# Attention stage: GpSimd finishing of the gated output split into a gate-scaling part and a product-and-split part on alternate steps

A Trainium2 kernel in raw Bass, reviewed for correctness before it was run.

## The reference

~~~python
import jax, jax.numpy as jnp
from jax import lax
import numpy as np
D_MODEL = 1024
BATCH = 1
SEQ = 2048
DEPTH = 2
CHUNK = 64
N_MIXERS = 2
N_ATTN_LAYERS = (DEPTH + 1) // 2
N_RNN_LAYERS = DEPTH // 2
ATTN_HEADS = 16
ATTN_HEAD_DIM = D_MODEL // ATTN_HEADS
ATTN_WIDTH = ATTN_HEADS * ATTN_HEAD_DIM
Q_BLOCK = 128
RNN_WIDTH = D_MODEL
RNN_BLOCK_WIDTH = 256
RNN_BLOCKS = RNN_WIDTH // RNN_BLOCK_WIDTH
CONV_WIDTH = 4
LRU_C = 8.0
DEEPNORM_ALPHA = (2.0 * DEPTH) ** 0.25
DEEPNORM_BETA = (8.0 * DEPTH) ** -0.25
LN_EPS = 1e-5
kernel_name = "fox_rglru_deepnorm_hybrid"
def layer_norm(x, g, b):
    xf = x.astype(jnp.float32)
    mu = jnp.mean(xf, axis=-1, keepdims=True)
    var = jnp.mean(jnp.square(xf - mu), axis=-1, keepdims=True)
    y = (xf - mu) * lax.rsqrt(var + LN_EPS) * g.astype(jnp.float32) + b.astype(jnp.float32)
    return y.astype(x.dtype)
def forgetting_attention(x, w_in, b_f, w_out):
    B, S, _ = x.shape
    H, Dh = ATTN_HEADS, ATTN_HEAD_DIM
    proj = jnp.einsum("bsd,de->bse", x, w_in)
    q, k, v, gate = jnp.split(proj[..., :4 * ATTN_WIDTH], 4, axis=-1)
    f_logit = proj[..., 4 * ATTN_WIDTH:].astype(jnp.float32) + b_f.astype(jnp.float32)
    cum = jnp.cumsum(jax.nn.log_sigmoid(f_logit), axis=1).transpose(0, 2, 1)
    def heads(t):
        return t.reshape(B, S, H, Dh).transpose(0, 2, 1, 3)
    q = heads(q) * (Dh ** -0.5)
    k = heads(k)
    v = heads(v)
    outs = []
    for blk in range(S // Q_BLOCK):
        q0 = blk * Q_BLOCK
        q1 = q0 + Q_BLOCK
        s = jnp.einsum("bhqd,bhkd->bhqk", q[:, :, q0:q1], k[:, :, :q1]).astype(jnp.float32)
        s = s + cum[:, :, q0:q1, None] - cum[:, :, None, :q1]
        causal = (q0 + jnp.arange(Q_BLOCK))[:, None] >= jnp.arange(q1)[None, :]
        p = jax.nn.softmax(jnp.where(causal, s, -jnp.inf), axis=-1)
        outs.append(jnp.einsum("bhqk,bhkd->bhqd", p.astype(v.dtype), v[:, :, :q1]))
    o = jnp.concatenate(outs, axis=2).transpose(0, 2, 1, 3).reshape(B, S, ATTN_WIDTH)
    return jnp.einsum("bse,ed->bsd", o * jax.nn.silu(gate), w_out)
def rglru_block(x, w_in, conv_w, conv_b, w_a, b_a, w_i, b_i, lam, w_out):
    B, S, _ = x.shape
    proj = jnp.einsum("bsd,de->bse", x, w_in)
    u, gate = jnp.split(proj, 2, axis=-1)
    u_pad = jnp.pad(u, ((0, 0), (CONV_WIDTH - 1, 0), (0, 0)))
    u = conv_b + sum(u_pad[:, tap:tap + S] * conv_w[tap] for tap in range(CONV_WIDTH))
    ub = u.reshape(B, S, RNN_BLOCKS, RNN_BLOCK_WIDTH)
    r = jax.nn.sigmoid(jnp.einsum("bsnc,ncd->bsnd", ub, w_a).reshape(B, S, RNN_WIDTH) + b_a)
    i = jax.nn.sigmoid(jnp.einsum("bsnc,ncd->bsnd", ub, w_i).reshape(B, S, RNN_WIDTH) + b_i)
    log_a = -LRU_C * r.astype(jnp.float32) * jax.nn.softplus(-lam.astype(jnp.float32))
    a = jnp.exp(log_a)
    bterm = jnp.sqrt(-jnp.expm1(2.0 * log_a)) * (i * u).astype(jnp.float32)
    def combine(left, right):
        a1, b1 = left
        a2, b2 = right
        return a1 * a2, a2 * b1 + b2
    _, h = lax.associative_scan(combine, (a, bterm), axis=1)
    y = h.astype(x.dtype) * jax.nn.silu(gate)
    return jnp.einsum("bse,ed->bsd", y, w_out)
def setup_inputs(seed: int = 0) -> dict:
    key = jax.random.key(seed)
    ks = jax.random.split(key, 16)
    nA, nR = N_ATTN_LAYERS, N_RNN_LAYERS
    f32 = jnp.float32
    x = jax.random.normal(ks[0], (BATCH, SEQ, D_MODEL), f32)
    ln_g = 1.0 + 0.02 * jax.random.normal(ks[1], (DEPTH, D_MODEL), f32)
    ln_b = 0.02 * jax.random.normal(ks[2], (DEPTH, D_MODEL), f32)
    attn_w_in = jax.random.normal(ks[3], (nA, D_MODEL, 4 * ATTN_WIDTH + ATTN_HEADS), f32) * D_MODEL ** -0.5
    attn_b_f = jax.random.uniform(ks[4], (nA, ATTN_HEADS), f32, 1.0, 4.0)
    attn_w_out = jax.random.normal(ks[5], (nA, ATTN_WIDTH, D_MODEL), f32) * (ATTN_WIDTH ** -0.5 * DEEPNORM_BETA)
    rnn_w_in = jax.random.normal(ks[6], (nR, D_MODEL, 2 * RNN_WIDTH), f32) * D_MODEL ** -0.5
    rnn_conv_w = jax.random.normal(ks[7], (nR, CONV_WIDTH, RNN_WIDTH), f32) * CONV_WIDTH ** -0.5
    rnn_conv_b = 0.02 * jax.random.normal(ks[8], (nR, RNN_WIDTH), f32)
    rnn_w_a = jax.random.normal(ks[9], (nR, RNN_BLOCKS, RNN_BLOCK_WIDTH, RNN_BLOCK_WIDTH), f32) * RNN_BLOCK_WIDTH ** -0.5
    rnn_b_a = 0.02 * jax.random.normal(ks[10], (nR, RNN_WIDTH), f32)
    rnn_w_i = jax.random.normal(ks[11], (nR, RNN_BLOCKS, RNN_BLOCK_WIDTH, RNN_BLOCK_WIDTH), f32) * RNN_BLOCK_WIDTH ** -0.5
    rnn_b_i = 0.02 * jax.random.normal(ks[12], (nR, RNN_WIDTH), f32)
    a0 = jax.random.uniform(ks[13], (nR, RNN_WIDTH), f32, 0.9, 0.999)
    rnn_lambda = jnp.log(a0) - jnp.log1p(-a0)
    rnn_w_out = jax.random.normal(ks[14], (nR, RNN_WIDTH, D_MODEL), f32) * (RNN_WIDTH ** -0.5 * DEEPNORM_BETA)
    return {
        "x": x, "ln_g": ln_g, "ln_b": ln_b,
        "attn_w_in": attn_w_in, "attn_b_f": attn_b_f, "attn_w_out": attn_w_out,
        "rnn_w_in": rnn_w_in, "rnn_conv_w": rnn_conv_w, "rnn_conv_b": rnn_conv_b,
        "rnn_w_a": rnn_w_a, "rnn_b_a": rnn_b_a, "rnn_w_i": rnn_w_i, "rnn_b_i": rnn_b_i,
        "rnn_lambda": rnn_lambda, "rnn_w_out": rnn_w_out,
    }
def reference(x, ln_g, ln_b, attn_w_in, attn_b_f, attn_w_out, rnn_w_in, rnn_conv_w,
              rnn_conv_b, rnn_w_a, rnn_b_a, rnn_w_i, rnn_b_i, rnn_lambda, rnn_w_out):
    for layer in range(DEPTH):
        idx = layer // N_MIXERS
        if layer % N_MIXERS == 0:
            h = forgetting_attention(x, attn_w_in[idx], attn_b_f[idx], attn_w_out[idx])
        else:
            h = rglru_block(x, rnn_w_in[idx], rnn_conv_w[idx], rnn_conv_b[idx],
                            rnn_w_a[idx], rnn_b_a[idx], rnn_w_i[idx], rnn_b_i[idx],
                            rnn_lambda[idx], rnn_w_out[idx])
        x = layer_norm(DEEPNORM_ALPHA * x + h, ln_g[layer], ln_b[layer])
    return x
_drawn_inputs = setup_inputs
def setup_inputs(seed=0):
    import zlib
    import numpy as np
    out = dict(_drawn_inputs(seed))
    spreads = {}
    factors = {'rnn_conv_b': 5.87, 'rnn_b_a': 64.0, 'rnn_b_i': 55.859}
    for name, (base, spread) in spreads.items():
        noise = np.random.default_rng([zlib.crc32(name.encode()), seed]).standard_normal(out[name].shape)
        drawn = base * np.exp(spread * noise) if base else spread * noise
        out[name] = __import__('jax').numpy.asarray(drawn.astype(out[name].dtype))
    for name, factor in factors.items():
        out[name] = (out[name] * factor).astype(out[name].dtype)
    return out
~~~

## The kernel before

This version passed the check below.

Parts that the change does not touch are left out, as marked.

~~~python
import itertools
from contextlib import ExitStack
import concourse.bass as bass
from concourse import mybir
P = 128
BANK = 512
ALU = mybir.AluOpType
ACT = mybir.ActivationFunctionType
F32 = mybir.dt.float32
F32R = mybir.dt.float32r
BF16 = mybir.dt.bfloat16
AX_X = mybir.AxisListType.X
HEADS = 16
HEAD_DIM = 64
CONV_WIDTH = 4
LRU_C = 8.0
LN_EPS = 1e-5
ALPHA = (2.0 * 2) ** 0.25
STRIP = 256
MASKED = 1e30
class Alloc:
    def __init__(self, nc, ctx, stage):
        self.nc, self.ctx, self.stage = nc, ctx, stage
    def sb(self, name, shape, dt=F32):
        return self.ctx.enter_context(self.nc.sbuf_tensor(f"{self.stage}_{name}", shape, dt))
    def ps(self, name, shape, dt=F32):
        return self.ctx.enter_context(self.nc.psum_tensor(f"{self.stage}_{name}", shape, dt))
    def sem(self, name):
        return self.nc.alloc_semaphore(f"{self.stage}_{name}")
def raw(ap):
    return ap.bitcast(F32)
HELD = {}
def project(nc, stage, x, w, groups, gate_bias=None, cum=None):
# ... lines 34 to 37 left out
    ident = HELD["ident"] = HELD["memory"].enter_context(nc.sbuf_tensor("ident", [P, P], F32))
    S, D = x.shape
    KC = D // P
    ST = S // P
    NS = S // BANK
    MT = STRIP // P
    TILES = MT * NS
    RING = 4
    EARLY = 2 * TILES
    WARM = 6
    w_v = w.rearrange("(c p) f -> p c f", p=P)
    strips = [(kind, col + j * STRIP, j, dst, g) for g, (kind, col, n, dst) in enumerate(groups) for j in range(n)]
    LAST = len(strips)
# ... lines 51 to 63 left out
    with ExitStack() as ctx:
# ... lines 65 to 110 left out
        def sync(sp, behind):
# ... lines 112 to 125 left out
            def store(t):
# ... lines 127 to 133 left out
                if kind == "split":
                    sp.dma_start(dst[:, j * STRIP + m * P:j * STRIP + (m + 1) * P, c * BANK:(c + 1) * BANK]
                                 .rearrange("t p s -> p t s"), raw(stg[s][:, :, :])).then_inc(stored[s], 16)
                elif kind == "rows":
                    hs = STRIP // HEAD_DIM
                    out = dst[q * 2 * P:(q + 1) * 2 * P, j * hs:(j + 1) * hs, :]
# ... lines 140 to 164 left out
            for strip in range(2, LAST):
                if strip + 1 < LAST:
                    load_strip(strip + 1)
                for q in range(TILES):
                    store(strip * TILES + q)
                    if strip == LAST - 1:
                        behind(q)
        def gpsimd(pool):
            nc.gpsimd.memset(ident[:, :], 0.0).then_inc(ident_ready, 1)
            pool.wait_ge(ident_ready, 1)
            nc.gpsimd.affine_select(out=ident[:, :], in_=ident[:, :], compare_op=ALU.not_equal, fill=1.0, base=0,
                                    pattern=[[-1, P]], channel_multiplier=1).then_inc(ident_ready, 1)
            first = (slice(None), slice(None), slice(0, P))
            pool.wait_ge(w_loaded[0], 16)
            nc.gpsimd.tensor_copy(wh[0][first], wst[first]).then_inc(w_first, 1)
            pool.wait_ge(w_first, 1)
            nc.gpsimd.tensor_tensor(wl[0][first], wst[first], raw(wh[0][first]), ALU.subtract).then_inc(w_first, 1)
            nc.gpsimd.memset(raw(wf[:, :, :, :]), 0.0).then_inc(f_zero, 1)
            for n in range(NS):
                pool.wait_ge(f_dve, 6 * n + 7)
# ... lines 185 to 313 left out
        def vector(dve, behind):
# ... lines 315 to 331 left out
            def take_low(t):
# ... lines 333 to 339 left out
                if scale != 1.0:
                    nc.vector.scalar_tensor_tensor(out=lo, in0=source(kind, s), scalar=scale, in1=raw(hi),
                                                   op0=ALU.mult, op1=ALU.subtract).then_inc(evac_l, 1)
                else:
                    nc.vector.tensor_tensor(lo, source(kind, s), raw(hi), ALU.subtract).then_inc(evac_l, 1)
# ... lines 345 to 351 left out
            def forget_sums(n):
# ... lines 353 to 362 left out
                nc.vector.tensor_copy(f_out[n][0].bitcast(F32R), fcum).then_inc(f_dve, 1)
                nc.vector.tensor_scalar(f_out[n][2].bitcast(F32R), fcum, -1.0, None, ALU.mult).then_inc(f_dve, 1)
                dve.wait_ge(f_dve, 6 * n + 5)
                nc.vector.tensor_tensor(f_out[n][1], fcum, f_out[n][0], ALU.subtract).then_inc(f_dve, 1)
                dve.wait_ge(f_dve, 6 * n + 6)
                nc.vector.tensor_scalar(f_out[n][3], f_out[n][1], -1.0, None, ALU.mult).then_inc(f_dve, 1)
            for t in range(4):
                low(t)
# ... lines 371 to 393 left out
        HELD["project"] = {
            "programs": (sync, gpsimd, tensor, scalar, vector), "last": LAST - 1,
            "products": lambda e: e.wait_ge(products, LAST * TILES),
            "out": lambda e: e.wait_ge(evac_h, LAST * TILES),
# ... lines 398 to 408 left out
def attend(nc, stage, qs, ks, vs, gs, cum, ys):
    pa, ident = HELD.pop("project"), HELD["ident"]
    pa_sync, pa_gpsimd, pa_tensor, pa_scalar, pa_vector = pa["programs"]
    S = qs.shape[2]
    D = qs.shape[1]
    QT = S // P
    GT = QT // 2
    GW = 2 * P
    STEPS = 2 * QT
    GROUPS = 2 * GT
    PAIRS = D // HEAD_DIM // 2
    PB = BANK // P
    n_chunks = [(s % QT) // PB + 1 for s in range(STEPS)]
    first = [sum(n_chunks[:s]) for s in range(STEPS)]
    CH = sum(n_chunks)
    ROWS = 4
    TURN_LAG = 3
    SKIP = 3
    SB, TB = 2, 4
    HG = GT // 2
    LAG = 4
    AR = LAG + 2
    ALL = GROUPS * PAIRS
# ... lines 432 to 441 left out
    SPLITS = splits_in[CH]
    LOWS = CH - SPLITS
# ... lines 444 to 446 left out
    with ExitStack() as ctx:
# ... lines 448 to 471 left out
        for k in range(2, ROWS):
            rows(probs, "probs", k, F32)
        gate = a.sb("gate", [HEAD_DIM, 4, GW])
        low_sum = a.sb("low_sum", [HEAD_DIM, 2, GW])
        scale = a.sb("scale", [HEAD_DIM, 2, HG, GW])
        att = a.sb("att", [HEAD_DIM, AR, GW])
        y = a.sb("y", [HEAD_DIM, GW])
        yh = a.sb("yh", [HEAD_DIM, 2, GW], F32R)
        yl = a.sb("yl", [HEAD_DIM, 2, GW], F32R)
        rden_rows = a.sb("rden_rows", [2 * HG, 2, P])
        copied = a.sb("copied", [P, PB, P])
        a.sb("free", [P, P])
        mask = a.sb("mask", [P, BANK])
        least = a.sb("least", [P, ROWS, PB])
        den = a.sb("den", [P, 2, 2 * HG])
        rden = a.sb("rden", [P, 2, 2 * HG])
        sps = [a.ps(f"sps{i}", [P, BANK]) for i in range(SB)]
        tps = [a.ps(f"tps{i}", [P, PB, P]) for i in range(TB)]
        ops = [a.ps(f"ops{i}", [P, 2, GW]) for i in range(2)]
        inverse_sums = nc.dram_tensor("inverse_sums", (2, HG * GW), F32, kind="Internal").ap()
        def result(n):
            if n < ALL - LAG:
                return yh[:, n % 2, :], yl[:, n % 2, :]
            return scale[:, n // HG % 2, n % HG, :].bitcast(F32R), gate[:, n % 4, :].bitcast(F32R)
        waited = a.sem("waited")
        const_ready = a.sem("const_ready")
# ... lines 498 to 520 left out
        scaled = a.sem("scaled")
        gated = a.sem("gated")
        y_ready = a.sem("y_ready")
        def beside_row(s, j):
# ... lines 525 to 533 left out
        def sync(sp, behind):
# ... lines 535 to 556 left out
            def load_head(it, hp):
# ... lines 558 to 564 left out
                A = HEAD_DIM
# ... lines 566 to 572 left out
                    sp.dma_start(raw(dst), src).then_inc(head_loaded[hp], 16)
                sp.dma_start(raw(val[hp][:, :, :]), vs[:, one, :].rearrange("(t p) h e -> p t (h e)", p=P))\
                    .then_inc(val_loaded[hp], 16)
            def load_gate(n):
                h, c = n // GT, n % GT * GW
                wait(sp, gated, 2 * (n - 3))
                sp.dma_start(gate[:, n % 4, :], gs[head_rows(h), c:c + GW]).then_inc(gate_loaded[n % 4], 16)
            def store_rden(f):
                sp.wait_ge(rden_out, f + 1)
                sp.dma_start(inverse_sums[f % 2].rearrange("(e p) -> e p", p=P), rden_rows[:, f % 2, :])\
                    .then_inc(rden_stored, 16)
            def load_scale(f):
                wait(sp, gated, 2 * HG * (f - 1))
                sp.wait_ge(rden_stored, 16 * (f + 1))
                sp.dma_start(scale[:, f % 2, :, :].rearrange("p g s -> p (g s)"),
                             inverse_sums[f % 2].partition_broadcast(HEAD_DIM)).then_inc(scale_loaded[f % 2], 16)
            def store_y(n):
                h, c = n // GT, n % GT * GW
                sp.wait_ge(y_ready, n + 1)
                for l, t in enumerate(result(n)):
                    sp.dma_start(ys[l, head_rows(h), c:c + GW], raw(t)).then_inc(y_stored[n % 2], 16)
            pa_sync(sp, lambda q: load_first_head(q) if q < S // BANK else None)
            pa["products"](sp)
            load_gate(0)
            load_gate(1)
            load_head(0, 1)
            pa["stored"](sp, pa["last"] + 1)
            for n in range(ALL):
                if n + 2 < ALL - LAG + 2:
                    load_gate(n + 2)
                if n == 0:
                    store_rden(0)
                    load_scale(0)
                if n % HG == HG - 2 and n + 2 < ALL:
                    store_rden(n // HG + 1)
                if n % HG == HG - 1 and n + 1 < ALL:
                    load_scale(n // HG + 1)
                store_y(n)
                if n == ALL - LAG - 1:
                    for m in range(ALL - LAG + 2, ALL):
                        load_gate(m)
                behind(n)
                ahead = n + LAG + 1
                if ahead % GROUPS == 0 and ahead < ALL:
                    load_head(ahead // GROUPS, 1)
                if ahead % GROUPS == GT and ahead // GROUPS + 1 < PAIRS:
                    load_head(ahead // GROUPS + 1, 0)
        def gpsimd(pool):
            pa_gpsimd(pool)
            pa["summed"](pool)
            nc.gpsimd.memset(mask[:, :], 0.0).then_inc(const_ready, 1)
            pool.wait_ge(const_ready, 1)
            nc.gpsimd.affine_select(out=mask[:, BANK - P:], in_=mask[:, BANK - P:], compare_op=ALU.is_ge, fill=MASKED,
                                    base=0, pattern=[[-1, P]], channel_multiplier=1).then_inc(const_ready, 1)
            pa["products"](pool)
            pool.wait_ge(const_ready, 2)
            nc.gpsimd.memset(raw(q2[1][HEAD_DIM:HEAD_DIM + 4, :]), 1.0).then_inc(ones_ready[1], 1)
            pool.wait_ge(ones_ready[1], 1)
            nc.gpsimd.memset(raw(k2[1][HEAD_DIM:HEAD_DIM + 4, :]), 1.0).then_inc(ones_ready[1], 1)
            pool.wait_ge(ones_ready[1], 2)
            pa["stored"](pool, pa["last"] + 1)
            def add_halves(n):
                pool.wait_ge(moved, 2 * n + 2)
                nc.gpsimd.tensor_tensor(att[:, n % AR, :], att[:, n % AR, :], low_sum[:, n % 2, :], ALU.add)\
                    .then_inc(summed, 1)
            def finish(n):
                b, f = n % 2, n // HG
                pool.wait_ge(gate_loaded[n % 4], 16 * (n // 4 + 1))
                pool.wait_ge(scale_loaded[f % 2], 16 * (f // 2 + 1))
                nc.gpsimd.tensor_tensor(gate[:, n % 4, :], scale[:, f % 2, n % HG, :], gate[:, n % 4, :], ALU.mult)\
                    .then_inc(scaled, 1)
                wait(pool, y_stored[b], 32 * (n // 2))
                wait(pool, scaled, n + 1)
                wait(pool, summed, n + 1)
                wait(pool, y_ready, n)
                nc.gpsimd.tensor_tensor(yh[:, b, :], att[:, n % AR, :], gate[:, n % 4, :], ALU.mult).then_inc(gated, 1)
                nc.gpsimd.tensor_tensor(y[:, :], att[:, n % AR, :], gate[:, n % 4, :], ALU.mult).then_inc(gated, 1)
                wait(pool, gated, 2 * n + 2)
                nc.gpsimd.tensor_tensor(yl[:, b, :], y[:, :], raw(yh[:, b, :]), ALU.subtract).then_inc(y_ready, 1)
            def split(it, s, j):
                i, g = s % QT, s // 2
                c, n = first[s] + j, width(s, j) // P
                at = (slice(None), slice(j * PB, j * PB + n), slice(i % 2 * P, (i % 2 + 1) * P))
                pool.wait_ge(high_out, it * CH + c + 1)
                nc.gpsimd.tensor_copy(ph[g % 2][at], copy_of(s, j)).then_inc(split_high, 1)
                pool.wait_ge(split_high, it * SPLITS + splits_in[c] + 1)
                nc.gpsimd.tensor_tensor(pl[g % 2][at], copy_of(s, j), raw(ph[g % 2][at]), ALU.subtract)\
                    .then_inc(split_out, 1)
            for k in range(PAIRS * STEPS + TURN_LAG + 3):
                if 0 <= k - TURN_LAG < PAIRS * STEPS:
                    it, s = divmod(k - TURN_LAG, STEPS)
                    for j in range(n_chunks[s]):
                        if on_pool(s, j):
                            split(it, s, j)
                n = (k - TURN_LAG - 3) // 2
                if k % 2 == 1 and n >= 0:
                    add_halves(n)
                    if n >= LAG:
                        finish(n - LAG)
        def tensor(pe):
            pa_tensor(pe)
            def score(it, s, j):
                hp, i = s // QT, s % QT
                if isinstance(it, int) and it == 0 and hp == 0:
                    if i % PB == 0 and j == 0:
                        pe.wait_ge(first_rows[i // PB], 128)
                elif i == 0 and j == 0:
                    wait(pe, head_loaded[hp], 128 * (it + hp))
                c = first[s] + j
                w = width(s, j)
                out = sps[c % SB][:, 0:w]
                wait(pe, scores_out, it * CH + c - SB + 1)
                keys = slice(j * BANK, j * BANK + w)
                K = HEAD_DIM + 4
                nc.tensor.matmul(out, q1[hp][:, i * P:(i + 1) * P], k1[hp][:, keys], start=True, stop=False)
                nc.tensor.matmul(out, q2[hp][0:K, i * P:(i + 1) * P], k2[hp][0:K, keys], start=False, stop=True)\
                    .then_inc(scored, 1)
            def turn(it, s, j):
                if j == 0:
                    wait(pe, probs_ready, it * STEPS + s + 1)
                c = first[s] + j
                past = chunks[c - TB]
                if on_pool(*past):
                    wait(pe, high_out, it * CH + c - TB + 1)
                else:
                    wait(pe, low_out, lows_before(it, c - TB) + 1)
                if it == 0 and c == 0:
                    pa["out"](pe)
                for k in range(width(s, j) // P):
                    t0 = (j * PB + k) * P
                    mm = nc.tensor.transpose(tps[c % TB][:, k, :], probs[s % ROWS][:, t0:t0 + P], ident[:, :])
                mm.then_inc(turned, 1)
            def weigh(it, g, lo, hi):
                hp, gh, b = g // GT, g % GT, g % 2
                KT = 2 * gh + 2
                if lo == 0:
                    if isinstance(it, int) and it == 0 and hp == 0:
                        if gh % 2 == 0:
                            pe.wait_ge(first_val[gh // 2], 16)
                    elif gh == 0:
                        wait(pe, val_loaded[hp], 16 * (it + hp))
                    c = first[2 * g + 1] + n_chunks[2 * g + 1]
                    wait(pe, low_out, it * LOWS + c - splits_in[c])
                    wait(pe, split_out, it * SPLITS + splits_in[c])
                    wait(pe, moved, 2 * (it * GROUPS + g - 1))
                    if g % HG == 0:
                        wait(pe, rden_out, (it * GROUPS + g) // HG)
                for kt in range(lo, hi):
                    c0 = P if kt == KT - 1 else 0
                    for t in (ph, pl):
                        mm = nc.tensor.matmul(ops[b][:, 0, c0:GW], val[hp][:, kt, :], t[b][:, kt, c0:GW],
                                              start=(kt == 0 and t is ph), stop=(kt == KT - 1 and t is pl))
                if hi == KT:
                    mm.then_inc(weighed, 1)
                    if g % HG == HG - 2:
                        f = (it * GROUPS + g) // HG
                        wait(pe, rden_ready, f + 1)
                        nc.tensor.transpose(ops[b][0:2 * HG, 1, 0:P], rden[:, f % 2, :], ident[:, :]).then_inc(rden_turned, 1)
            def step(it, s, begun):
                t_it, t_s = (it, s - TURN_LAG) if s >= TURN_LAG else (it - 1, s - TURN_LAG + STEPS)
                g = (s - TURN_LAG - 2) // 2
                w_it, w_g = (it, g) if g >= 0 else (it - 1, g + GROUPS)
                turning = (s >= TURN_LAG or begun) and t_s < STEPS
                weighing = (g >= 0 or begun) and w_g < GROUPS
                KT = 2 * (w_g % GT) + 2
                lo, hi = (0, KT // 2) if (s - TURN_LAG) % 2 == 0 else (KT // 2, KT)
                scoring = s < STEPS
                scores_now = n_chunks[s] if scoring else 0
# ... lines 741 to 743 left out
                for j in range(parts):
                    if order and order[j][0]:
                        turn(t_it, t_s, order[j][1])
                    elif order:
                        score(it, s, order[j][1])
                    if weighing:
# ... lines 750 to 754 left out
            for s in range(STEPS):
                step(0, s, False)
            for it in range(1, PAIRS):
                for s in range(STEPS):
                    step(it, s, True)
            for s in range(STEPS, STEPS + 2 + TURN_LAG):
                step(PAIRS - 1, s, True)
        def scalar(act, beside):
            pa_scalar(act)
            pa["products"](act)
            def exps(it, s):
                i, g = s % QT, s // 2
                w = (i + 1) * P
                wait(act, scores_out, it * CH + first[s] + n_chunks[s])
                f = (it * GROUPS + g) // HG
                wait(act, rden_ready, f - 1)
                nc.scalar.activation(probs[s % ROWS][:, 0:w], probs[s % ROWS][:, 0:w], ACT.Exp,
                                     bias=least[:, s % ROWS, n_chunks[s] - 1:n_chunks[s]], scale=-1.0,
                                     accum_out=den[:, f % 2, s % (2 * HG):s % (2 * HG) + 1]).then_inc(probs_ready, 1)
            def high(it, s, j):
                i, g = s % QT, s // 2
# ... lines 776 to 786 left out
            def move(it, g):
                n, b = it * GROUPS + g, g % 2
                act.wait_ge(weighed, n + 1)
                if n == 0:
                    pa["stored"](act, pa["last"] + 1)
                if n % HG == HG - 2:
                    f = n // HG
                    act.wait_ge(rden_turned, f + 1)
                    wait(act, rden_stored, 16 * (f - 1))
                    nc.scalar.activation(rden_rows[:, f % 2, :], ops[b][0:2 * HG, 1, 0:P], ACT.Copy).then_inc(rden_out, 1)
                wait(act, summed, n - 1)
                wait(act, gated, 2 * (n - AR + 1))
                nc.scalar.activation(att[:, n % AR, :], ops[b][0:HEAD_DIM, 0, :], ACT.Copy).then_inc(moved, 1)
                nc.scalar.activation(low_sum[:, b, :], ops[b][HEAD_DIM:P, 0, :], ACT.Copy).then_inc(moved, 1)
            def step(it, s, begun):
                def at(d, run):
                    n = s - d
                    if n >= 0 and n < STEPS:
                        run(it, n)
                    elif n < 0 and begun:
                        run(it - 1, n + STEPS)
                at(TURN_LAG, lambda t, n: [high(t, n, j) for j in range(n_chunks[n])])
                at(1, exps)
                if (s - TURN_LAG) % 2 == 0:
                    at(TURN_LAG + 3, lambda t, n: move(t, n // 2))
            for s in range(STEPS):
                step(0, s, False)
            for it in range(1, PAIRS):
                for s in range(STEPS):
                    step(it, s, True)
                    if it == PAIRS - 1:
                        beside(s)
            for s in range(STEPS, STEPS + 3 + TURN_LAG):
                step(PAIRS - 1, s, False)
        def vector(dve, beside):
            def ones(strip):
# ... lines 823 to 830 left out
            def take(it, s, j):
# ... lines 832 to 844 left out
                else:
                    nc.vector.tensor_scalar(out, scores, 1.0, before, ALU.mult, ALU.min, accum_out=found)\
                        .then_inc(scores_out, 1)
            def low(it, s, j):
# ... lines 849 to 854 left out
            def invert(it, g):
                f = (it * GROUPS + g) // HG
                if g % HG == HG - 1:
                    wait(dve, probs_ready, it * STEPS + 2 * g + 2)
                    wait(dve, rden_turned, f - 1)
                    nc.vector.reciprocal(rden[:, f % 2, :], den[:, f % 2, :]).then_inc(rden_ready, 1)
            def finish(n):
                f = n // HG
                dve.wait_ge(y_ready, n)
                dve.wait_ge(gate_loaded[n % 4], 16 * (n // 4 + 1))
                dve.wait_ge(scale_loaded[f % 2], 16 * (f // 2 + 1))
                nc.vector.tensor_tensor(gate[:, n % 4, :], scale[:, f % 2, n % HG, :], gate[:, n % 4, :], ALU.mult)\
                    .then_inc(scaled, 1)
                dve.wait_ge(scaled, n + 1)
                dve.wait_ge(summed, n + 1)
                high_, low_ = result(n)
                nc.vector.tensor_tensor(high_, att[:, n % AR, :], gate[:, n % 4, :], ALU.mult).then_inc(gated, 1)
                nc.vector.tensor_tensor(y[:, :], att[:, n % AR, :], gate[:, n % 4, :], ALU.mult).then_inc(gated, 1)
                dve.wait_ge(gated, 2 * n + 2)
                nc.vector.tensor_tensor(low_, y[:, :], raw(high_), ALU.subtract).then_inc(y_ready, 1)
            def step(it, s, begun):
                def at(d, run):
                    n = s - d
                    if n >= 0 and n < STEPS:
                        run(it, n)
                    elif n < 0 and begun:
                        run(it - 1, n + STEPS)
                t_it, t_s = (it, s - TURN_LAG) if s >= TURN_LAG else (it - 1, s - TURN_LAG + STEPS)
                turning = (s >= TURN_LAG or begun) and t_s < STEPS
                scores_now = n_chunks[s] if s < STEPS else 0
                turns = n_chunks[t_s] if turning else 0
# ... lines 886 to 894 left out
            for s in range(STEPS):
                step(0, s, False)
            for it in range(1, PAIRS):
                for s in range(STEPS):
                    step(it, s, True)
                    if it == PAIRS - 1:
                        beside(s)
            for s in range(STEPS, STEPS + 3 + TURN_LAG):
                step(PAIRS - 1, s, False)
            for n in range(ALL - LAG, ALL):
                finish(n)
        HELD["attend"] = {
            "programs": (sync, gpsimd, tensor, scalar, vector),
            "scored": lambda e: e.wait_ge(scored, (PAIRS - 1) * CH + first[QT]),
            "last_scored": lambda e: e.wait_ge(scored, PAIRS * CH),
            "weighed": lambda e, n: e.wait_ge(weighed, n),
            "turned": lambda e: e.wait_ge(turned, PAIRS * CH),
            "scores_out": lambda e: e.wait_ge(scores_out, PAIRS * CH),
            "low_out": lambda e: (e.wait_ge(low_out, PAIRS * LOWS), e.wait_ge(split_out, PAIRS * SPLITS)),
            "moved": lambda e: (e.wait_ge(moved, 2 * ALL), e.wait_ge(rden_out, ALL // HG)),
            "stored": lambda e, n: [e.wait_ge(y_stored[b], 32 * ((n - b) // 2 + 1)) for b in range(2)],
            "groups": ALL, "half": GT,
# ... lines 917 to 919 left out
def recur(nc, stage, us, gs, conv_w, conv_b, w_a, b_a, w_i, b_i, lam, w_out, x1, ln_g, ln_b, out):
# ... lines 921 to 924 left out
    GROUPS = at["groups"]
    S, D = x1.shape
    ys1 = nc.dram_tensor("y_gated", (2, D, S), F32, kind="Internal").ap()
    KC, ST = D // P, S // P
    NC = S // BANK
    BLOCKS = w_a.shape[0]
    CT = 2
    STEPS = BLOCKS * NC
    STRIPS = 4 * BLOCKS
    TILES = STRIPS * NC
    RING = 4
    HALO = CONV_WIDTH - 1
    NPAR = CONV_WIDTH + 4
    KT = D // P
    EARLY = 2 * NC
    LATE = TILES - 2 * NC
    DH = D // BANK
    YW = 2 * P
    WP = 4
    CP = KC // WP
    KEPT = ST // 2
# ... lines 946 to 983 left out
    with ExitStack() as ctx:
# ... lines 985 to 1009 left out
        uc = [a.sb(f"uc{i}", [P, CT, BANK]) for i in range(2)]
        gate = a.sb("gate", [P, CT, BANK])
        uh = a.sb("uh", [P, CT, BANK], F32R)
        ul = a.sb("ul", [P, CT, BANK], F32R)
# ... lines 1014 to 1024 left out
        r_, i_, a_, q_ = (work[:, k, :].rearrange("p (t s) -> p t s", t=CT) for k in range(4))
        yl, yh = a_.bitcast(F32R), q_.bitcast(F32R)
        def psum(t):
            return banks[t % RING // 2][:, t % 2, :]
# ... lines 1029 to 1089 left out
        carried = a.sem("carried")
        gated = a.sem("gated")
        y_split = a.sem("y_split")
        block = ctx.enter_context(nc.Block())
# ... lines 1094 to 1104 left out
        def _(sp):
# ... lines 1106 to 1152 left out
            def load_gate(n):
                wait(sp, y_split, 2 * n)
                stored_through(sp, tile_of(n // NC * 4 + 3, n % NC))
                sp.dma_start(gate[:, :, :], g_v[:, features(n), positions(n)]).then_inc(g_loaded, 16)
            def store_y(n):
                for k, y in enumerate((yh, yl)):
                    sp.wait_ge(y_split, 2 * n + 1 + k)
                    sp.dma_start(y_v[k, :, features(n), positions(n)], raw(y)).then_inc(y_stored, 16)
# ... lines 1161 to 1281 left out
            for s in range(RING):
                sp.wait_ge(m_stored[s], 16 * (2 * (ST // RING) + (1 if s == (ST - 1) % RING else 0)))
        @block.gpsimd
        def _(pool):
            def scale_rows(r, n):
                m = ST * r + n
                pool.wait_ge(normed, m + 1)
                nc.gpsimd.tensor_tensor(residual(r, n), residual(r, n), gain[:, :], ALU.mult).then_inc(gained, 1)
                pool.wait_ge(gained, m + 1)
                nc.gpsimd.tensor_tensor(residual(r, n), residual(r, n), shift[:, :], ALU.add).then_inc(shifted, 1)
            at_gpsimd(pool)
            pool.wait_ge(p_loaded, 32)
# ... lines 1294 to 1296 left out
            for j in range(BLOCKS):
                wait(pool, convolved, j * NC * HALO * CT)
                nc.gpsimd.memset(u[:, :, 0:HALO], 0.0).then_inc(clear, 1)
            pool.wait_ge(p_loaded, 64)
            for n in range(ST - 1):
                scale_rows(1, n)
        @block.tensor
        def _(pe):
# ... lines 1305 to 1311 left out
            def merge_tile(r, n):
                j = n // 2
                pe.wait_ge(y_loaded[j % 4], 16 * (j // 4 + (1 if r or j % 4 >= 2 else 0) + (r * (1 if j % 4 < 2 else 2))))
                if r == 0:
                    pe.wait_ge(summed, (n - 4 if n < 6 else n - 2) + 1)
                elif n < 2:
                    pe.wait_ge(evac, LATE + 2 * NC - 2 + 2 * n)
                else:
# ... lines 1320 to 1410 left out
        TAP, CB, BA, BI, LAM = 0, CONV_WIDTH, CONV_WIDTH + 1, CONV_WIDTH + 2, CONV_WIDTH + 3
        T_ABS, T_EXP, T_ONE, T_LN, T_DIFF, T_SAME, T_REC, T_SP = range(8)
        @block.scalar
        def _(act):
# ... lines 1415 to 1438 left out
            def nonlinear(n):
                act.wait_ge(gates, n + 1)
                if n == 0:
                    act.wait_ge(decay_ready, 2)
                    act.wait_ge(x_turned, 2 * ST)
                    for s in range(RING):
                        act.wait_ge(m_stored[s], 16 * (ST // RING))
                wait(act, gated, n)
                for k, (v, bias) in enumerate(((r_, BA), (i_, BI))):
                    for t in range(CT):
# ... lines 1449 to 1515 left out
        def _(dve):
# ... lines 1517 to 1521 left out
            T = lambda k: tiny[:, k, :]
# ... lines 1523 to 1526 left out
            def add_rows(r, n):
# ... lines 1528 to 1531 left out
                nc.vector.scalar_tensor_tensor(out=row, in0=row, scalar=ALPHA, in1=m_psum(r, n)[:, :, :],
                                               op0=ALU.mult, op1=ALU.add).then_inc(summed, 1)
                dve.wait_ge(summed, m + 1)
                for h in range(DH):
# ... lines 1536 to 1541 left out
            def norm_rows(r, n):
# ... lines 1543 to 1546 left out
                nc.vector.tensor_scalar(residual(r, n), residual(r, n), mean_var[:, b, 0:1], rstd[:, b, 1:2],
                                        ALU.subtract, ALU.mult).then_inc(normed, 1)
            def last_rows():
                n, m, b = ST - 1, 2 * ST - 1, (ST - 1) % 2
# ... lines 1551 to 1553 left out
                for h in range(DH):
                    dve.wait_ge(m_products, m + h + 1)
                    nc.vector.scalar_tensor_tensor(out=halves[:, h, :], in0=halves[:, h, :], scalar=ALPHA,
                                                   in1=m_psum(1, n)[:, h, :], op0=ALU.mult, op1=ALU.add).then_inc(summed, 1)
                    dve.wait_ge(summed, m + h + 1)
                    nc.vector.bn_stats(stats[:, b, h, :], halves[:, h, :]).then_inc(stat, 1)
# ... lines 1560 to 1567 left out
                for h in range(DH):
                    cols = slice(h * BANK, (h + 1) * BANK)
                    nc.vector.scalar_tensor_tensor(out=halves[:, h, :], in0=halves[:, h, :], scalar=mean_var[:, b, 0:1],
                                                   in1=gain[:, cols], op0=ALU.subtract, op1=ALU.mult).then_inc(normed, 1)
                    dve.wait_ge(normed, m + h + 1)
                    nc.vector.scalar_tensor_tensor(out=halves[:, h, :], in0=halves[:, h, :], scalar=rstd[:, b, 1:2],
                                                   in1=shift[:, cols], op0=ALU.mult, op1=ALU.add).then_inc(last_shifted, 1)
            def low(t):
                for b in range(2):
# ... lines 1577 to 1594 left out
            def convolve(n):
                for k in range(HALO):
                    for t in range(CT):
# ... lines 1598 to 1603 left out
                        nc.vector.scalar_tensor_tensor(out=uc[n % 2][:, t, :], in0=u[:, t, k:k + BANK],
                                                       scalar=column(par[:, k, :], n, t), in1=uc[n % 2][:, t, :],
                                                       op0=ALU.mult, op1=ALU.add).then_inc(convolved, 1)
            def split_u(n):
                dve.wait_ge(convolved, (n + 1) * HALO * CT)
# ... lines 1609 to 1612 left out
            def feed(n):
                dve.wait_ge(sig, 2 * CT * (n + 1))
                nc.vector.tensor_tensor(i_, i_, uc[n % 2][:, :, :], ALU.mult).then_inc(inputs, 1)
            def remainder(n):
                dve.wait_ge(squared, n + 1)
                dve.wait_ge(decayed, 2 * CT * (n + 1))
                nc.vector.scalar_tensor_tensor(out=r_, in0=q_, scalar=1.0, in1=r_, op0=ALU.add, op1=ALU.mult)\
                    .then_inc(rest, 1)
            def scan(n):
                dve.wait_ge(rooted, n + 1)
                dve.wait_ge(inputs, n + 1)
                nc.vector.tensor_tensor(i_, i_, r_, ALU.mult).then_inc(fed, 1)
                dve.wait_ge(fed, n + 1)
                if n % NC:
                    dve.wait_ge(carried, n)
                for t in range(CT):
                    nc.vector.tensor_tensor_scan(i_[:, t, :], a_[:, t, :], i_[:, t, :], carry[:, t:t + 1] if n % NC else 0.0,
                                                 ALU.mult, ALU.add).then_inc(scanned, 1)
                dve.wait_ge(scanned, CT * (n + 1))
                nc.vector.tensor_copy(carry[:, :], i_[:, :, BANK - 1:BANK].rearrange("p t s -> p (t s)")).then_inc(carried, 1)
                dve.wait_ge(g_loaded, 16 * (n + 1))
                nc.vector.tensor_tensor(gate[:, :, :], gate[:, :, :], i_, ALU.mult).then_inc(gated, 1)
                dve.wait_ge(gated, n + 1)
                nc.vector.tensor_copy(yh, gate[:, :, :]).then_inc(y_split, 1)
                dve.wait_ge(y_split, 2 * n + 1)
                nc.vector.tensor_tensor(yl, gate[:, :, :], raw(yh), ALU.subtract).then_inc(y_split, 1)
            def parameters():
                own(nc.vector.tensor_scalar(T(T_DIFF), T(T_ONE), -1.0, None, ALU.add))
# ... lines 1641 to 1644 left out
                own(nc.vector.tensor_tensor(T(T_SAME), T(T_LN), T(T_SAME), ALU.add))
                own(nc.vector.tensor_tensor(T(T_REC), T(T_REC), T(T_SAME), ALU.mult))
                own(nc.vector.tensor_tensor(T(T_REC), T(T_REC), T(T_EXP), ALU.mult))
                own(nc.vector.tensor_scalar(T(T_SP), par[:, LAM, :], -1.0, 0.0, ALU.mult, ALU.max))
                own(nc.vector.tensor_tensor(T(T_SP), T(T_SP), T(T_REC), ALU.add))
                nc.vector.tensor_scalar(decay[:, :], T(T_SP), LRU_C, None, ALU.mult).then_inc(decay_ready, 1)
                nc.vector.tensor_scalar(ndecay[:, :], T(T_SP), -LRU_C, None, ALU.mult).then_inc(decay_ready, 1)
            def beside(s):
                if s >= 2 * ST - 4:
# ... lines 1654 to 1713 left out
_INS = ["x", "ln_g", "ln_b", "attn_w_in", "attn_b_f", "attn_w_out", "rnn_w_in", "rnn_conv_w", "rnn_conv_b",
        "rnn_w_a", "rnn_b_a", "rnn_w_i", "rnn_b_i", "rnn_lambda", "rnn_w_out"]
def build(nc, t, out):
    _, S, D = t["x"].shape
    x = t["x"].rearrange("b s d -> (b s) d")
    out = out.rearrange("b s d -> (b s) d")
    def dram(name, shape):
        return nc.dram_tensor(name, shape, F32, kind="Internal").ap()
# ... lines 1722 to 1734 left out
def kernel(**inputs):
# ... lines 1736 to 1741 left out
    for name in _INS:
        v = _np.ascontiguousarray(inputs[name])
        arrays[f"in_{name}"] = v
        args[name] = nc.dram_tensor(f"in_{name}", v.shape, _mybir.dt.from_np(v.dtype), kind="ExternalInput").ap()
    out = nc.dram_tensor("out", inputs["x"].shape, F32, kind="ExternalOutput").ap()
# ... lines 1747 to 1750 left out
~~~

## The change

The change takes the GpSimd finishing of each attention group apart so that its dependent operations do not sit back to back. `scale_gate` multiplies the gate by the inverse softmax sums on odd steps, next to `add_halves`. `finish` forms the gated product and its high and low parts on even steps. The product is now computed once into `y`, and the high part is a rounding copy of it, which replaces a second two-input multiply with a cheaper one-input copy. The loop gets one more trip so that the last deferred finish has a place.

~~~diff
--- before.py
+++ after.py
@@ -634,21 +634,24 @@
             def add_halves(n):
                 pool.wait_ge(moved, 2 * n + 2)
                 nc.gpsimd.tensor_tensor(att[:, n % AR, :], att[:, n % AR, :], low_sum[:, n % 2, :], ALU.add)\
                     .then_inc(summed, 1)
-            def finish(n):
-                b, f = n % 2, n // HG
+            def scale_gate(n):
+                f = n // HG
                 pool.wait_ge(gate_loaded[n % 4], 16 * (n // 4 + 1))
                 pool.wait_ge(scale_loaded[f % 2], 16 * (f // 2 + 1))
                 nc.gpsimd.tensor_tensor(gate[:, n % 4, :], scale[:, f % 2, n % HG, :], gate[:, n % 4, :], ALU.mult)\
                     .then_inc(scaled, 1)
+            def finish(n):
+                b = n % 2
                 wait(pool, y_stored[b], 32 * (n // 2))
                 wait(pool, scaled, n + 1)
                 wait(pool, summed, n + 1)
                 wait(pool, y_ready, n)
-                nc.gpsimd.tensor_tensor(yh[:, b, :], att[:, n % AR, :], gate[:, n % 4, :], ALU.mult).then_inc(gated, 1)
                 nc.gpsimd.tensor_tensor(y[:, :], att[:, n % AR, :], gate[:, n % 4, :], ALU.mult).then_inc(gated, 1)
-                wait(pool, gated, 2 * n + 2)
+                pool.wait_ge(gated, 2 * n + 1)
+                nc.gpsimd.tensor_copy(yh[:, b, :], y[:, :]).then_inc(gated, 1)
+                pool.wait_ge(gated, 2 * n + 2)
                 nc.gpsimd.tensor_tensor(yl[:, b, :], y[:, :], raw(yh[:, b, :]), ALU.subtract).then_inc(y_ready, 1)
             def split(it, s, j):
                 i, g = s % QT, s // 2
                 c, n = first[s] + j, width(s, j) // P
@@ -657,9 +660,9 @@
                 nc.gpsimd.tensor_copy(ph[g % 2][at], copy_of(s, j)).then_inc(split_high, 1)
                 pool.wait_ge(split_high, it * SPLITS + splits_in[c] + 1)
                 nc.gpsimd.tensor_tensor(pl[g % 2][at], copy_of(s, j), raw(ph[g % 2][at]), ALU.subtract)\
                     .then_inc(split_out, 1)
-            for k in range(PAIRS * STEPS + TURN_LAG + 3):
+            for k in range(PAIRS * STEPS + TURN_LAG + 4):
                 if 0 <= k - TURN_LAG < PAIRS * STEPS:
                     it, s = divmod(k - TURN_LAG, STEPS)
                     for j in range(n_chunks[s]):
                         if on_pool(s, j):
@@ -667,9 +670,11 @@
                 n = (k - TURN_LAG - 3) // 2
                 if k % 2 == 1 and n >= 0:
                     add_halves(n)
                     if n >= LAG:
-                        finish(n - LAG)
+                        scale_gate(n - LAG)
+                elif n >= LAG:
+                    finish(n - LAG)
         def tensor(pe):
             pa_tensor(pe)
             def score(it, s, j):
                 hp, i = s // QT, s % QT
~~~

## The check

The check is the build for the chip, then a run in the instruction-level simulator with its race detector on. The run must end, and the outputs must be finite and agree with the reference within bounds. The ways it can end:

A. it passes
B. a data race: two accesses to the same memory (SBUF, PSUM or DRAM) that nothing orders, a PSUM bank conflict among them
C. a semaphore race: a wait that different increments can meet, or an increment or clear that is not ordered with a wait and can change what the wait sees
D. deadlock or hang: instructions wait on each other for ever, whether the build finds the cycle, the simulator stops, or the run times out
E. NaN or inf turns up in an output or on the way
F. wrong values: finite, but they differ from the reference by more than the check allows
G. a read of memory that was never written or still holds another tile's data, or an access out of bounds
H. the build refuses the kernel: no space, an operand or instruction that the hardware rules do not allow, or a check of the builder such as low-precision accumulation
I. the chip stops the program with an error

## The review, before the run

Sizes: S = 2048 and D = 1024 give QT = 16, STEPS = 32, GROUPS = 16, PAIRS = 8 and ALL = 128. HG = 4, LAG = 4, AR = 6, TURN_LAG = 3.

**Order of `scale_gate` and `finish` on GpSimd (least trust).** The index is `n = (k - TURN_LAG - 3) // 2`, that is `(k - 6) // 2`. Even k = 2m and odd k = 2m + 1 both give n = m - 3, so the even trip of a pair comes first.
- k = 13: n = 3, `add_halves(3)`; n < LAG, so nothing more.
- k = 14: n = 4 and k is even, so `elif n >= LAG` runs `finish(0)`.
- k = 15: n = 4, `add_halves(4)`, then `scale_gate(0)`.

`finish(0)` therefore stands ahead of `scale_gate(0)` in the same instruction stream. Its first wait, on `y_stored[0]`, has threshold 0. The next is `wait(pool, scaled, n + 1)`, which needs `scaled >= 1`.

`scaled` is incremented in two places. One is GpSimd's `scale_gate`, still behind this wait. The other is the vector `finish`, which runs only for n = 124..127 and begins with `dve.wait_ge(y_ready, n)`, so `y_ready >= 124`. `y_ready` is raised only by the two `finish` bodies, so it stays 0. Nothing can raise `scaled`.

The Trainium skill's "Trainium Architecture — The Big Picture" describes each engine as its own instruction stream, synchronised with the others only through semaphores. No later GpSimd instruction can pass the blocked wait.

**How the stall spreads.** `summed` stops at 4, from `add_halves(0..3)`. ScalarE's `move(6)` needs `summed >= 5` and stops. GpSimd's splits stop after k = 14, which is step 11, so PE's `weigh` stops on `split_out` or `moved`. SP stops in `store_y(0)` on `y_ready >= 1`. No engine can release another.

**Tail of the loop.** The bound `TURN_LAG + 4` makes k = 262 the last trip. There n = 128, which calls `finish(124)`. GpSimd has `scale_gate` only for 0..123, and the vector engine already finishes 124. If the order were repaired with this call left in, group 124 would be processed twice and `gated` and `y_ready` inflated. The even branch needs `finish(n - LAG - 1)` with a guard of `n > LAG`. That places `finish(0)` at k = 16 and `finish(123)` at k = 262.

**Checked and safe, given a correct order.**
- `y` before `yh`: the copy follows `pool.wait_ge(gated, 2 * n + 1)`, and the subtraction follows `2 * n + 2`. Two increments per group are kept.
- Reuse of `y`: `wait(pool, y_ready, n)` orders the new product after the previous subtraction.
- Reuse of `yh` and `yl`: `wait(pool, y_stored[b], 32 * (n // 2))` matches two stores of 16 per group.
- Reuse of `att`: `wait(act, gated, 2 * (n - AR + 1))` asks for both increments of group n - 6. The read of `att` is now under the first of them.
- Reuse of `gate`: `wait(sp, gated, 2 * (n - 3))` in `load_gate(n)` covers all of group n - 4.
- Reuse of `scale`: `load_scale(f)` waits for `2 * HG * (f - 1)`, which includes the groups of fill f - 2.
- Dropping `gate_loaded` and `scale_loaded` from `finish` is covered through `scaled`.
- Numerics: `yh` is a rounding of the stored fp32 product, and `yl` is the difference from that same product. The form `tensor_copy` into an F32R tile is already used for `ph`.
- Engine rules: every new GpSimd operand is in SBUF, and the shapes agree at [64, 256].

**Other letters.** The program halts before any changed arithmetic runs, so wrong values, NaN and a race over `gate` do not get a chance to come first.

Chances: A 2%, B 1%, C 1%, D 94%, E 0%, F 1%, G 0%, H 1%, I 0%.
Forecast: D

## The result

The version deadlocked.

~~~text
DeadlockException: Deadlock detected!
simulate(): machine quiescent with 42 timeline(s) still parked — deadlock:
  core 0 I-21454: parked on SemWait { wait: SyncWait { sync_type: semaphore, id: 161, ant_name: Some("at_split_out"), wait_mode: sem_ge_imm, wait_value: Some(5), wait_reg: None }, receive_overhead_ns: 8 }
  core 0 I-21456: parked on DeviceAcquire { device: Engine { engine: Activation, component: WAIT_STAGE }, role: OTHER, parts: DeviceParts { mask: 65535, mode: 0 } }
  core 0 I-21458: parked on DeviceAcquire { device: Engine { engine: Activation, component: WAIT_STAGE }, role: OTHER, parts: DeviceParts { mask: 65535, mode: 0 } }
  core 0 I-21460: parked on DeviceAcquire { device: Engine { engine: Activation, component: WAIT_STAGE }, role: OTHER, parts: DeviceParts { mask: 65535, mode: 0 } }
  core 0 I-21462: parked on DeviceAcquire { device: Engine { engine: Activation, component: WAIT_STAGE }, role: OTHER, parts: DeviceParts { mask: 65535, mode: 0 } }
  core 0 I-21465: parked on DeviceAcquire { device: Engine { engine: Activation, component: WAIT_STAGE }, role: OTHER, parts: DeviceParts { mask: 65535, mode: 0 } }
  core 0 I-2212: parked on SemWait { wait: SyncWait { sync_type: semaphore, id: 171, ant_name: Some("at_scaled"), wait_mode: sem_ge_imm, wait_value: Some(1), wait_reg: None }, receive_overhead_ns: 8 }
  core 0 I-25672: parked on SemWait { wait: SyncWait { sync_type: semaphore, id: 158, ant_name: Some("at_high_out"), wait_mode: sem_ge_imm, wait_value: Some(30), wait_reg: None }, receive_overhead_ns: 7 }
  core 0 I-25674: parked on DeviceAcquire { device: Engine { engine: DVE, component: WAIT_STAGE }, role: OTHER, parts: DeviceParts { mask: 65535, mode: 0 } }
  core 0 I-25676: parked on DeviceAcquire { device: Engine { engine: DVE, component: WAIT_STAGE }, role: OTHER, parts: DeviceParts { mask: 65535, mode: 0 } }
  core 0 I-25678: parked on DeviceAcquire { device: Engine { engine: DVE, component: WAIT_STAGE }, role: OTHER, parts: DeviceParts { mask: 65535, mode: 0 } }
  core 0 I-536: parked on SemWait { wait: SyncWait { sync_type: semaphore, id: 173, ant_name: Some("at_y_ready"), wait_mode: sem_ge_imm, wait_value: Some(1), wait_reg: None }, receive_overhead_ns: 0 }
  core 0 I-9490: parked on DeviceAcquire { device: Engine { engine: PE, component: WAIT_STAGE }, role: OTHER, parts: DeviceParts { mask: 65535, mode: 0 } }
  core 0 I-9490: parked on SemWait { wait: SyncWait { sync_type: semaphore, id: 158, ant_name: Some("at_high_out"), wait_mode: sem_ge_imm, wait_value: Some(29), wait_reg: None }, receive_overhead_ns: 29 }
[cut]
~~~

## The repair

A later version passed the same check. Against the failing version:

~~~diff
--- before.py
+++ after.py
@@ -661,19 +661,19 @@
                 pool.wait_ge(split_high, it * SPLITS + splits_in[c] + 1)
                 nc.gpsimd.tensor_tensor(pl[g % 2][at], copy_of(s, j), raw(ph[g % 2][at]), ALU.subtract)\
                     .then_inc(split_out, 1)
             for k in range(PAIRS * STEPS + TURN_LAG + 4):
                 if 0 <= k - TURN_LAG < PAIRS * STEPS:
                     it, s = divmod(k - TURN_LAG, STEPS)
                     for j in range(n_chunks[s]):
                         if on_pool(s, j):
                             split(it, s, j)
-                n = (k - TURN_LAG - 3) // 2
+                n = (k - TURN_LAG - 4) // 2
                 if k % 2 == 1 and n >= 0:
                     add_halves(n)
                     if n >= LAG:
                         scale_gate(n - LAG)
                 elif n >= LAG:
                     finish(n - LAG)
         def tensor(pe):
             pa_tensor(pe)
             def score(it, s, j):
~~~

## Why

**The fault.** It lies in how one index drives two branches. `n = (k - TURN_LAG - 3) // 2` is `(k - 6) // 2`, so the trips pair up as even k and the odd k after it, with the even trip first. The change put `scale_gate(n - LAG)` on odd trips and `finish(n - LAG)` on even ones. For each of groups 0 to 123, the consumer of the scaled gate therefore comes before its producer in the same GpSimd stream.

**Code order on GpSimd.**
- k = 13 gives n = 3: the splits of step 10 if any, then `add_halves(3)`; no `scale_gate`, since n < LAG.
- k = 14 gives n = 4: the splits of step 11 if any, then `finish(0)`.
- k = 15 gives n = 4: the splits of step 12 if any, then `add_halves(4)` and `scale_gate(0)`.

The waiter is `wait(pool, scaled, n + 1)` in `finish(0)`, with threshold 1. The increment it needs is in `scale_gate(0)`, which is later in the same stream. The only other printed increment of `scaled` is in the vector engine's `finish`, which starts at n = 124 behind `dve.wait_ge(y_ready, n)`. GpSimd thus waits for an instruction queued behind its own wait.

**The message.** I-2212 is parked on `at_scaled` with value 1. The vector engine's waits on `scaled` begin at 125, so among the printed lines only GpSimd's `finish(0)` can ask for 1. I-536 is parked on `at_y_ready` with value 1, which is SP in `store_y(0)`.

The rest follows from GpSimd standing still. `at_split_out` never reaches 5. Its waiter, I-21454, is probably on ScalarE, since the entries beside it are queued for the Activation wait stage.

PE's I-9490 waits for `at_high_out` at 29. In `turn` that is `c - TB + 1 = 29`, so c = 32, the first chunk of step 14, waiting for chunk 28, the first of step 13. I-25672, probably on the vector engine, waits for 30.

A fitting reading is that the fifth split belongs to step 12, which GpSimd would issue at k = 15. ScalarE then cannot reuse the copy buffer for chunk 28, and `high_out` stays at 28.

**The repair.** One line does it: `n = (k - TURN_LAG - 4) // 2`, that is `(k - 7) // 2`. Odd trips keep their old n, so `add_halves` and `scale_gate` stay on the same trips. Even trips get an n smaller by one, so the odd trip now comes first in each pair. `scale_gate(0)` is at k = 15 and `finish(0)` at k = 16.

The same line mends the tail. With the old index, the last trip, k = 262, gave n = 128 and `finish(124)`, a group the vector engine owns. It now gives n = 127 and `finish(123)`, the last GpSimd group. The loop bound `TURN_LAG + 4` was already what this schedule needs.

This is a cure. It puts the producer ahead of the consumer and changes no wait or increment inside the routines. The single product in `y`, its copy into `yh`, and the two `gated` increments are untouched by the repair and have nothing to do with the fault.

**Not settled.** The bodies of `high`, `low` and `on_pool` are left out, so the step of the fifth split and the exact line where ScalarE stood are inferred. The message list is also cut.

## On a chip

Yes: the chip would hang in the same place, because GpSimd would wait on a semaphore whose only reachable increment is later in its own instruction stream. The Trainium skill's "Debugging Trainium Hangs" names an unsatisfiable set of semaphore waits as a cause of hangs, and the run would end in an execute timeout; this was not run on a chip.

## The review in hindsight

The review was right, and the deciding step was to list k = 13, 14 and 15 with n worked out, which put `finish(0)` ahead of `scale_gate(0)`. It then closed the escape by checking that the vector engine's increment of `scaled` sits behind `y_ready >= 124`. It also found the stray `finish(124)` at k = 262. Its proposed `finish(n - LAG - 1)` with guard `n > LAG` gives the same schedule as the repair.

Its account of how the stall spreads is less good. It says "ScalarE's `move(6)` needs `summed >= 5` and stops" and "PE's `weigh` stops on `split_out` or `moved`". The tool shows a wait on `at_split_out` at 5, probably ScalarE's, and PE on `at_high_out` at 29, which is a wait of `turn`. By the printed `step`, `move(6)` falls at ScalarE's step 19, while the high parts of step 13 come at step 16. What those high parts wait for is left out, so the review could not have read it. None of this touches the forecast.

## What to carry to other kernels

When a routine is cut in two and the halves go to different trips of one loop, write out the first few trips with the index worked out and check that the producing half comes first in that engine's own order. A floor division by two pairs each trip with one neighbour, and the offset's parity decides whether the even or the odd trip leads. Work the last trip too: the same offset decides which group it names, and a group owned by another engine may be touched.
